# Down projection of both FFNs: which units use the seven-product form, where the last two units sit in SBUF, form and tail scheduling, and the path of the kept column blocks into the residual update

A Trainium2 kernel in raw Bass, reviewed for correctness before it was run.

## The reference

~~~python
import math
import jax, jax.numpy as jnp
from jax import lax
import numpy as np
D_MODEL = 2048
BATCH = 1
SEQ = 256
DEPTH = 1
CHUNK = 64
D_MIX = D_MODEL
D_LRU = D_MIX // 2
N_LRU_HEADS = 8
LRU_HEAD_DIM = D_LRU // N_LRU_HEADS
D_SC = D_MIX - D_LRU
N_SC_GROUPS = 16
SC_GROUP_DIM = D_SC // N_SC_GROUPS
LRU_CONV_W = 4
SC_CONV_W = 3
RG_C = 8.0
D_FF = 5632
EPS = 1e-6
D_IN = 2 * D_LRU + 3 * D_SC
kernel_name = "hybrid_rglru_shortconv_macaron_block"
def rmsnorm(x, g):
    xf = x.astype(jnp.float32)
    y = xf * lax.rsqrt(jnp.mean(xf * xf, axis=-1, keepdims=True) + EPS)
    return (y * g.astype(jnp.float32)).astype(x.dtype)
def swiglu(x, w_gate, w_up, w_down):
    return (jax.nn.silu(x @ w_gate) * (x @ w_up)) @ w_down
def causal_dwconv(x, w, b=None):
    k_w = w.shape[0]
    s = x.shape[1]
    xp = jnp.pad(x, ((0, 0), (k_w - 1, 0), (0, 0)))
    y = xp[:, 0:s] * w[0]
    for k in range(1, k_w):
        y = y + xp[:, k:k + s] * w[k]
    if b is not None:
        y = y + b
    return y
def rg_lru(x, w_r, b_r, w_i, b_i, lam):
    bsz, s, _ = x.shape
    xh = x.reshape(bsz, s, N_LRU_HEADS, LRU_HEAD_DIM)
    r = jax.nn.sigmoid(jnp.einsum('bshd,hde->bshe', xh, w_r) + b_r).reshape(bsz, s, D_LRU)
    i = jax.nn.sigmoid(jnp.einsum('bshd,hde->bshe', xh, w_i) + b_i).reshape(bsz, s, D_LRU)
    log_a = -RG_C * r.astype(jnp.float32) * jax.nn.softplus(-lam.astype(jnp.float32))
    a = jnp.exp(log_a)
    mult = jnp.sqrt(-jnp.expm1(2.0 * log_a))
    b = mult * (i.astype(jnp.float32) * x.astype(jnp.float32))
    def combine(left, right):
        a_l, b_l = left
        a_r, b_r_ = right
        return a_l * a_r, a_r * b_l + b_r_
    _, h = lax.associative_scan(combine, (a, b), axis=1)
    return h.astype(x.dtype)
def setup_inputs(seed: int = 0) -> dict:
    key = jax.random.key(seed)
    ks = jax.random.split(key, 32)
    f32 = jnp.float32
    def nrm(k, shape, fan_in):
        return jax.random.normal(k, shape, f32) * (fan_in ** -0.5)
    def gain(k, shape):
        return 1.0 + 0.05 * jax.random.normal(k, shape, f32)
    L = DEPTH
    u = jax.random.uniform(ks[20], (L, D_LRU), f32, 0.9, 0.999)
    a0 = u ** (1.0 / RG_C)
    lam = jnp.log(a0) - jnp.log1p(-a0)
    return {
        "x": jax.random.normal(ks[0], (BATCH, SEQ, D_MODEL), f32),
        "ffn1_pre_g": gain(ks[1], (L, D_MODEL)),
        "ffn1_w_gate": nrm(ks[2], (L, D_MODEL, D_FF), D_MODEL),
        "ffn1_w_up": nrm(ks[3], (L, D_MODEL, D_FF), D_MODEL),
        "ffn1_w_down": nrm(ks[4], (L, D_FF, D_MODEL), D_FF),
        "ffn1_post_g": gain(ks[5], (L, D_MODEL)),
        "mix_pre_g": gain(ks[6], (L, D_MODEL)),
        "w_in": nrm(ks[7], (L, D_MODEL, D_IN), D_MODEL),
        "lru_conv_w": nrm(ks[8], (L, LRU_CONV_W, D_LRU), LRU_CONV_W),
        "lru_conv_b": 0.01 * jax.random.normal(ks[9], (L, D_LRU), f32),
        "lru_w_r": nrm(ks[10], (L, N_LRU_HEADS, LRU_HEAD_DIM, LRU_HEAD_DIM), LRU_HEAD_DIM),
        "lru_b_r": 0.01 * jax.random.normal(ks[11], (L, N_LRU_HEADS, LRU_HEAD_DIM), f32),
        "lru_w_i": nrm(ks[12], (L, N_LRU_HEADS, LRU_HEAD_DIM, LRU_HEAD_DIM), LRU_HEAD_DIM),
        "lru_b_i": 0.01 * jax.random.normal(ks[13], (L, N_LRU_HEADS, LRU_HEAD_DIM), f32),
        "lru_lambda": lam,
        "sc_conv_w": nrm(ks[14], (L, SC_CONV_W, D_SC), SC_CONV_W),
        "w_out": nrm(ks[15], (L, D_MIX, D_MODEL), D_MIX),
        "mix_post_g": gain(ks[16], (L, D_MODEL)),
        "ffn2_pre_g": gain(ks[17], (L, D_MODEL)),
        "ffn2_w_gate": nrm(ks[18], (L, D_MODEL, D_FF), D_MODEL),
        "ffn2_w_up": nrm(ks[19], (L, D_MODEL, D_FF), D_MODEL),
        "ffn2_w_down": nrm(ks[21], (L, D_FF, D_MODEL), D_FF),
        "ffn2_post_g": gain(ks[22], (L, D_MODEL)),
    }
def reference(x, ffn1_pre_g, ffn1_w_gate, ffn1_w_up, ffn1_w_down, ffn1_post_g,
              mix_pre_g, w_in, lru_conv_w, lru_conv_b, lru_w_r, lru_b_r, lru_w_i, lru_b_i,
              lru_lambda, sc_conv_w, w_out, mix_post_g,
              ffn2_pre_g, ffn2_w_gate, ffn2_w_up, ffn2_w_down, ffn2_post_g):
    h = x
    for l in range(DEPTH):
        f = swiglu(rmsnorm(h, ffn1_pre_g[l]), ffn1_w_gate[l], ffn1_w_up[l], ffn1_w_down[l])
        h = h + 0.5 * rmsnorm(f, ffn1_post_g[l])
        u = rmsnorm(h, mix_pre_g[l])
        z = u @ w_in[l]
        o = np.cumsum([0, D_LRU, D_LRU, D_SC, D_SC, D_SC]).tolist()
        lru_x = z[..., o[0]:o[1]]
        lru_gate = z[..., o[1]:o[2]]
        sc_b = z[..., o[2]:o[3]]
        sc_c = z[..., o[3]:o[4]]
        sc_x = z[..., o[4]:o[5]]
        xc = causal_dwconv(lru_x, lru_conv_w[l], lru_conv_b[l])
        y_lru = rg_lru(xc, lru_w_r[l], lru_b_r[l], lru_w_i[l], lru_b_i[l], lru_lambda[l])
        y_lru = y_lru * jax.nn.gelu(lru_gate)
        y_sc = sc_b * causal_dwconv(sc_c * sc_x, sc_conv_w[l])
        y = jnp.concatenate([y_lru, y_sc], axis=-1) @ w_out[l]
        h = h + rmsnorm(y, mix_post_g[l])
        f = swiglu(rmsnorm(h, ffn2_pre_g[l]), ffn2_w_gate[l], ffn2_w_up[l], ffn2_w_down[l])
        h = h + 0.5 * rmsnorm(f, ffn2_post_g[l])
    return h
_drawn_inputs = setup_inputs
def setup_inputs(seed=0):
    import zlib
    import numpy as np
    out = dict(_drawn_inputs(seed))
    spreads = {}
    factors = {'lru_conv_b': 3.309, 'lru_b_r': 64.0, 'lru_b_i': 52.549, 'ffn2_post_g': 3.577}
    for name, (base, spread) in spreads.items():
        noise = np.random.default_rng([zlib.crc32(name.encode()), seed]).standard_normal(out[name].shape)
        drawn = base * np.exp(spread * noise) if base else spread * noise
        out[name] = __import__('jax').numpy.asarray(drawn.astype(out[name].dtype))
    for name, factor in factors.items():
        out[name] = (out[name] * factor).astype(out[name].dtype)
    return out
~~~

## The kernel before

This version passed the check below.

Parts that the change does not touch are left out, as marked.

~~~python
import concourse.bass as bass
from concourse import mybir
from contextlib import ExitStack
P = 128
TOK = 2
W = 512
GK = 2
SLOTS = 4
EPS = 1e-6
def hybrid_block_kernel(nc, x, f1_pre, f1_wg, f1_wu, f1_wd, f1_post, mix_pre, w_in, conv_w, conv_b,
                        w_r, b_r, w_i, b_i, lam, sc_w, w_out, mix_post, f2_pre, f2_wg, f2_wu, f2_wd,
                        f2_post, out):
    f32, f32r = mybir.dt.float32, mybir.dt.float32r
    ALU, ACT, AX = mybir.AluOpType, mybir.ActivationFunctionType, mybir.AxisListType
    ds = bass.ds
    D, F = f1_wg.shape[1], f1_wg.shape[2]
    DIN = w_in.shape[2]
    DL = lam.shape[1]
    HEADS = w_r.shape[1]
    TAPS_A, TAPS_B = conv_w.shape[1], sc_w.shape[1]
    T = TOK * P
    KD, KF = D // P, F // P
    MC = W // P
    NC = D // W
    FC = F // W
    JC = DL // W
    GP, GF = KD // GK, KF // GK
# ... lines 28 to 60 left out
    PAIRS = (FC - 1) // 2
    HALVES = 2 * PAIRS
    UNITS = HALVES * GP
    SEVEN = (0, 2, 4, 6)
    NS = len(SEVEN)
# ... lines 66 to 68 left out
    FORM, n_forms = {}, 0
    for p in range(GP):
        for name in (("D1", "S1", "S2", "S4") if p in SEVEN else ("D2", "D1")):
            FORM[p, name] = n_forms
            n_forms += 1
    FORM_END = n_forms
    FORM[0, "D2"] = n_forms
    n_forms += 1
    FORMS = [slice(FORM[p, name], FORM_END, 6) for p, name in ((0, "D1"), (1, "D1"), (1, "D2"), (0, "S1"), (0, "S2"), (0, "S4"))]
    FORMS.insert(1, slice(FORM[0, "D2"], n_forms))
    NF = len(FORMS)
    ROUNDS = TOK + 2 * TOK * PAIRS
    EVAC = 7
    assert FC == 2 * PAIRS + 1 and SEVEN == (0, 2, 4, 6) and NS % 2 == 0
    DU = GF - SLOTS
    DS = tuple(range(1, DU - 2, 2))
    ND = len(DS)
    N1, N5, N6, N7, N2, N4, N3, N8 = range(8)
    S1, S2, S4, D1 = range(4)
    assert GF == 22 and NC == 4 and ND == 8 and DS[-1] == DU - 3
    def lin(q, a, b):
        it, c = q
        return a * c + b if isinstance(it, int) else it * (2 * a) + (a * c + b)
    def rows(w):
        return w[0].rearrange("(k p) n -> p k n", p=P)
    ffn_w = {0: (rows(f1_wg), rows(f1_wu), rows(f1_wd)), 1: (rows(f2_wg), rows(f2_wu), rows(f2_wd))}
    w_in_v, w_out_v = rows(w_in), rows(w_out)
    x_v, out_v = rows(x), rows(out)
    keep = nc.dram_tensor("resid_keep", [P, TOK, D], f32, kind="Internal").ap()
    ctx = ExitStack()
    with ctx:
        def sb(name, shape, dt=f32):
            return ctx.enter_context(nc.sbuf_tensor(name, shape, dt))
        def sem(name):
            return ctx.enter_context(nc.semaphore(name))
        ring_at = (nc.sbuf_base + 31) // 32 * 32
        raw = sb("raw", [P, SLOTS, GK, W])
        w_hi = sb("w_hi", [P, SLOTS, GK, W], f32r)
        w_lo = sb("w_lo", [P, SLOTS, GK, W], f32r)
# ... lines 108 to 115 left out
        NB = 2 * KD + (TAPS_A + 4 + TAPS_B) * HEADS
# ... lines 117 to 146 left out
        act_x, o = at("act_x", [P, TOK, W], o)
        assert o <= 4 * KF * T
        def over(name, shape, dt, place):
            return nc.alloc_sbuf_tensor_at(name, shape, dt, offset=place)
        ring = 4 * SLOTS * GK * W
        resid_at = ring_at + 3 * ring + 2 * 4 * KD * T
        u_raw = [over(f"u_raw{n}", [P, 2, 4, W], f32, a) for n, a in enumerate((ring_at, resid_at))]
        u_lo = [over(f"u_lo{n}", [P, 2, 4, W], f32r, a) for n, a in enumerate((ring_at, resid_at))]
        u_hi = [over(f"u_hi{n}", [P, 2, 4, W], f32r, a) for n, a in enumerate((ring_at + 2 * ring, ring_at + ring))]
        t_hi = over("t_hi", [P, 3, W], f32r, resid_at + 4 * TOK * D)
        xT_at, gpost_at = ring_at + 3 * ring, resid_at + 4 * TOK * D
        xg = over("xg", [P, ND, 4, 2, P], f32r, xT_at)
        xg32 = over("xg32", [P, ND, 4, 2, P], f32, xT_at)
        unit_size = 4 * 4 * W
        d_places = [(resid_at, ring_at + ring), (ring_at, ring_at + 2 * ring),
                    (resid_at + unit_size, ring_at + ring + unit_size), (ring_at + unit_size, ring_at + 2 * ring + unit_size),
                    (xT_at, xT_at + unit_size), (xT_at + 2 * unit_size, xT_at + 3 * unit_size)]
        d_raw = [over(f"d_raw{n}", [P, 4, W], f32, a) for n, (a, _) in enumerate(d_places)]
        d_lo = [over(f"d_lo{n}", [P, 4, W], f32r, a) for n, (a, _) in enumerate(d_places)]
        d_hi = [over(f"d_hi{n}", [P, 4, W], f32r, a) for n, (_, a) in enumerate(d_places)]
        form_tmp = over("form_tmp", [P, 2, ND, P], f32, resid_at + unit_size)
        rest_of = over("rest_of", [P, TOK, 2, W], f32, region_at)
        dsum = over("dsum", [P, 3, W], f32, gpost_at)
        dsum_lo = over("dsum_lo", [P, 3, W], f32r, gpost_at)
        dsum_hi = over("dsum_hi", [P, 3, W], f32r, gpost_at + 4 * 3 * W)
        def d_place(p):
            return p % 4 if p < DU - 2 else p - (DU - 6)
        def kept(c):
            return (hid, hid_x)[c]
        def unit(ring_of, p):
            return ring_of[p % 4 // 2][:, p % 2]
        def half(q):
# ... lines 179 to 198 left out
        ps = ctx.enter_context(nc.psum_tensor("ps", [P, 8 * W], f32))
        XP, HD = 4, 6
        def bank(n, width=W, start=0):
            if isinstance(n, int):
                return ps[:, n * W + start:n * W + start + width]
            return ps[:, ds(n * W + start, width)]
        def columns(n, width=W):
            return slice(n * width, n * width + width) if isinstance(n, int) else ds(n * width, width)
        def part(t):
# ... lines 208 to 264 left out
        act_ready = sem("act_ready")
        pair_hid = sem("pair_hid")
        hT_out = sem("hT_out")
        x32_done = sem("x32_done")
        form_sum, form_hi, form_lo = sem("form_sum"), sem("form_hi"), sem("form_lo")
        resid_kept, resid_back = sem("resid_kept"), sem("resid_back")
        d_full = [sem(f"d_full{n}") for n in range(4)]
        d_hi_done, d_lo_done, d_used = sem("d_hi_done"), sem("d_lo_done"), sem("d_used")
        d_pair, d_sums = sem("d_pair"), sem("d_sums")
        dsum_hi_done, dsum_lo_done = sem("dsum_hi_done"), sem("dsum_lo_done")
        d_form, d_form_hi, d_form_lo = sem("d_form"), sem("d_form_hi"), sem("d_form_lo")
        n1_done, n1_out = sem("n1_done"), sem("n1_out")
        n6_done, n7_done = sem("n6_done"), sem("n7_done")
        rest_ready = sem("rest_ready")
        rest_added = sem("rest_added")
        def seven(q, p):
            return p in SEVEN and (q[1] > 0 or p > 0)
        def d_loaded(f, p):
            return 16 * (f * len(range(p % 4, DU, 4)) + p // 4 + 1)
        def d_count(f, p):
            return DU * f + p + 1
        def ds_count(f, p):
            return ND * f + DS.index(p) + 1
        def unit_count(f, q, p):
            return lin(q, GP, UNITS * f + p + 1)
        def seven_count(f, q, n):
            return lin(q, NS, NS * HALVES * f + n + 1 - (f + 1))
        def sums_count(f, q, n):
            return lin(q, 2 * NS, 2 * (NS * HALVES * f + n + 1 - (f + 1)))
        def raw_count(f, q, p):
            per = 32 if p in SEVEN else 16
# ... lines 296 to 302 left out
        BLOCKS = [(0, 0), (0, 1), (1, 0), (1, 1), (0, 2), (0, 3), (1, 2), (1, 3)]
        NBLK = len(BLOCKS)
        CONV_W, CONV_B, B_R, B_I, LAM, SC_W = (
            3 * KD + HEADS * n for n in (0, TAPS_A, TAPS_A + 1, TAPS_A + 2, TAPS_A + 3, TAPS_A + 4))
        HI_FIRST = ("split:0 hi:0 split:1 hi:1 split:2 split:3 hi:2 hi:3 split:4 hi:4 split:5 hi:5 "
                    "split:6 split:7 hi:6 hi:7")
        LO_FIRST = HI_FIRST.replace("hi", "lo")
        HI = ("square:0 split:0 hi:0 split:1 split:2 square:1 hi:1 split:3 hi:2 hi:3 split:4 hi:4 "
              "split:5 hi:5 split:6 split:7 hi:6 hi:7")
        LO = ("post:0 update:0 update:1 split:0 lo:0 split:1 post:1 split:2 update:2 lo:1 update:3 "
              "lo:2 update:4 lo:3 bank:0 update:5 split:4 lo:4 bank:1 update:6 lo:5 split:6 "
              "update:7 split:7 lo:6 lo:7")
        LO_REST = LO.replace("post:0", "rest:0 post:0").replace("split:1", "rest:1 split:1")
        POOL_SPLITS = ((), (3, 5), (3, 5))
        def order(steps):
            return [(what, int(n)) for what, n in (step.split(":") for step in steps.split())]
        PHASE = ("up1", "in", "up2")
        Z = [(kind, jc) for kinds in (("gate", "lru"), ("c", "x", "b")) for jc in range(JC) for kind in kinds]
        Z_COL = {kind: n * DL for n, kind in enumerate(("lru", "gate", "b", "c", "x"))}
        NZ = len(Z)
        Z_SCALE = {(q + 1, 3 if q else 5): q for q in range(NZ)}
        Z_TAKE = {(q + 2, 0): q for q in range(NZ - 1)}
# ... lines 325 to 327 left out
        Y_PART = {(6, 6): 0, (8, 0): 1, (8, 5): 2, (NZ, 5): 3}
        block = ctx.enter_context(nc.Block())
        @block.sync
        def _(sync):
            def load(pl, j, src):
# ... lines 333 to 335 left out
                sync.dma_start(raw[:, s], src).then_inc(raw_full[s], 16)
            def load_gain(g, first=0):
                sync.dma_start(gpost[:, first:], g[:, first:].broadcast_to([P, D - first])).then_inc(gpost_in, 16)
            def load_small_b():
# ... lines 340 to 352 left out
            def ffn(f):
                up, down = starts[f"up{f + 1}"], starts[f"down{f + 1}"]
                w_gate, w_up, w_down = ffn_w[f]
                for j in range(GP):
                    load_chunk(Place(up), w_gate, 0, [j])
                    for k in (X_LOADS[j] if f == 0 else ()):
                        t, c = BLOCKS[k]
                        sync.dma_start(resid[:, t, columns(c)], x_v[:, t, columns(c)]).then_inc(x_in[k], 16)
                if f == 0:
                    load_small_b()
                for j in range(GP):
                    load_chunk(Place(up + GP), w_up, 0, [j])
                    if f == 1 and j == 3:
                        sync.wait_ge(resid_new, 2 * NBLK)
                        sync.dma_start(keep, resid[:]).then_inc(resid_kept, 16)
                load_half(f, w_gate, (0, 0))
                with sync.Fori(0, PAIRS - 1) as it:
# ... lines 370 to 372 left out
                for j in range(GF):
# ... lines 374 to 378 left out
                    if j == 5:
                        sync.wait_ge(unit_used, unit_count(f, (0, HALVES - 1), 7))
                        load_gain((f1_post, f2_post)[f])
                pl = Place(down + GF)
                load_chunk(pl, w_down, 1, range(GF))
                for p in range(DU):
                    if p % 2 and p < 4:
                        sync.wait_ge(lo_ready, pl.count(GF - 4 + p))
                    elif p == 2:
                        sync.wait_ge(d_form, 8 * (f + 1))
                    elif p >= 4:
                        sync.wait_ge(d_used, d_count(f, p - 4))
                    sync.dma_start(d_raw[d_place(p)].rearrange("p (k n) c -> p k (n c)", k=GK),
                                   w_down[:, GK * p:GK * p + GK, 2 * W:4 * W]).then_inc(d_full[p % 4], 16)
                last = Place(down + 2 * GF)
                for j in range(2 * SLOTS):
                    if j == 2:
                        sync.wait_ge(d_used, d_count(f, DS[-1]))
                    if j < SLOTS:
                        sync.dma_start(raw[:, last.slot(j)], w_down[:, GK * (DU + j):GK * (DU + j) + GK, columns(2)]
                                       ).then_inc(raw_full[last.slot(j)], 16)
                    else:
                        load(last, j, w_down[:, GK * (DU + j - SLOTS):GK * (DU + j - SLOTS) + GK, columns(3)])
                    if j == SLOTS - 1:
                        load_gain((f1_post, f2_post)[f], 2 * W)
                        for t in range(TOK):
                            sync.dma_start(resid[:, t], keep[:, t] if f else x_v[:, t]).then_inc(resid_back, 16)
            def load_half(f, w, q):
                it, c = q
                for p in range(GP):
                    if q[1] == 0 and p < 4:
                        old = Place(starts[f"up{f + 1}"])
                        if p < 2:
                            sync.wait_ge(lo_ready, old.count(2 * GP - 3 + 2 * p))
                        elif p == 2:
                            sync.wait_ge(blk_sq, NBLK * (2 * f + 1))
                            if f:
                                sync.wait_ge(resid_kept, 16)
                    first = W + 2 * W * (c // 2)
                    def cols(b, n):
                        return (slice(first + b * W, first + b * W + n * W) if isinstance(it, int)
                                else ds(it * (2 * W) + (first + b * W), n * W))
                    raw_u = unit(u_raw, p)
                    if seven(q, p):
                        n = SEVEN.index(p)
                        if q[1] or n > 2:
                            sync.wait_ge(pair_used, seven_count(f, q, n - 2))
# ... lines 426 to 437 left out
            X_LOADS = ((0, 1), (2,), (3,), (4, 5, 6, 7), (), (), (), ())
            ffn(0)
            for q, (kind, jc) in enumerate(Z):
                if q == 1:
                    sync.wait_ge(fg_done, TOK * NC)
                    load_gain(mix_post)
                    sync.wait_ge(w_used, starts["in"])
# ... lines 445 to 451 left out
            for n in range(TOK * NC):
                t, c = n // NC, n % NC
                sync.wait_ge(resid_new, 2 * NBLK + n + 1)
                sync.dma_start(out_v[:, t, columns(c)], resid[:, t, columns(c)]).then_inc(stored, 16)
            sync.wait_ge(stored, 16 * TOK * NC)
        @block.gpsimd
# ... lines 458 to 525 left out
        def _(act):
            sc = nc.scalar
            act.dma_start(small_a[:], f1_pre[0].rearrange("(k p) -> k p", p=P)).then_inc(small_a_in, 16)
            act.wait_ge(pool_set, 1)
            sc.activation(act_g[:, 0, 0:1], power[:, 0:1], ACT.Copy).then_inc(table_in, 1)
            act.wait_ge(table_in, 1)
            def split(pl, j):
                s = pl.slot(j)
                act.wait_ge(raw_full[s], pl.loaded(j))
                if not pl.first(j):
                    act.wait_ge(w_used, pl.freed(j))
                sc.copy(w_hi[:, s], raw[:, s]).then_inc(hi_ready, 1)
            def bank_square(n, t, out=act_g):
                sc.activation(out[:, t], bank(n * 2 + t), ACT.Square,
# ... lines 540 to 576 left out
            def hidden_copy(f, r, src, first, t):
                act.wait_ge(hid_xp, r)
                tiles = slice(first, first + MC) if isinstance(first, int) else ds(first, MC)
                sc.copy(hT32[:, tiles, part(t)], bank(src).rearrange("p (m q) -> p m q", q=P)).then_inc(hT_out, 1)
            def pair_copy(f, q, n, src=XB):
                t, k = n // 2, n % 2
# ... lines 583 to 589 left out
            def form_hi_of(f, *ns):
                for n in ns:
                    act.wait_ge(form_sum, NF * f + n + 1)
                    sc.copy(xf[:, FORMS[n], 0], xf32[:, FORMS[n], 1]).then_inc(form_hi, 1)
            FORMS_AT = {GP + 5: (0, 1), GP + 6: (2,), GP + 7: (3,)}
            def first_chunks(f):
                pl = Place(starts[f"up{f + 1}"])
                for j in range(GP, 2 * GP):
                    if j < GP + 4:
                        block_squares(2 * f, j - GP)
                    if f == 0 and j == GP + 6:
                        act.wait_ge(lam_neg, 1)
                        sc.activation(soft[:, 1], soft[:, 0], ACT.Sigmoid).then_inc(lam_sig, 1)
                    split(pl, j)
                    form_hi_of(f, *FORMS_AT.get(j, ()))
# ... lines 605 to 608 left out
                for t in range(TOK):
                    sc.activation(act_g[:, t], bank(t), ACT.Silu, scale=rstd[:, 1, t:t + 1]).then_inc(silu_done, 1)
                half_hi(f, (0, 0), 1)
            def half_hi(f, q, p):
# ... lines 613 to 615 left out
                if seven(q, p):
                    act.wait_ge(pair_sum[SEVEN.index(p) % 2], pair_count(f, q, SEVEN.index(p)))
                sc.copy(unit(u_hi, p), unit(u_raw, p)).then_inc(unit_hi, 1)
            def sums_hi(f, q, p):
                n = SEVEN.index(p)
                if q[1] or n > 1:
                    act.wait_ge(unit_used, seven_used(f, q, n, 1))
                act.wait_ge(sums_done, sums_count(f, q, n))
                sc.copy(t_hi[:], tsum[:, (q[1] * NS + n) % 2]).then_inc(t_hi_done, 1)
            def m1_copy(f, q):
                it, c = q
# ... lines 627 to 631 left out
                else:
                    act.wait_ge(hid_xp, lin(q, TOK, ROUNDS * f))
                sc.copy(product(q, 0), bank(M1)).then_inc(m1_out, 1)
            def half_copy(f, q, n):
                if q[1] == 0 and n < TOK:
# ... lines 637 to 671 left out
            def hidden_hi(f, b):
                r = ROUNDS * f + (TOK if b == 0 else TOK + 2 * TOK * ((b + 1) // 2))
                act.wait_ge(hT_out, r)
                tiles = slice(MC * b, MC * b + MC)
                sc.copy(hT_hi[:, tiles], hT32[:, tiles]).then_inc(hT_hi_done, 1)
            def summed_chunks(g0, n_groups, hook):
                with act.Fori(0, NC - 1) as it:
# ... lines 679 to 685 left out
            def ffn(f):
# ... lines 687 to 694 left out
                for j in range(GF):
                    if j == 0:
                        act.wait_ge(unit_used, unit_count(f, (0, HALVES - 1), 6))
                    if j == 2:
                        act.wait_ge(unit_used, unit_count(f, (0, HALVES - 1), 7))
                    if j == GP:
                        for n in range(2 * TOK):
                            pair_copy(f, (0, HALVES), n, M5 + n)
                    split(Place(down), j)
                    if j % 2 == 0 and j // 2 + 2 < FC:
                        hidden_hi(f, j // 2 + 2)
                for j in range(GF):
                    if j == GP:
                        act.wait_ge(w_used, Place(down).count(GF - 1))
                        for t in range(TOK):
                            bank_square(0, t, kept(0))
                    split(Place(down + GF), j)
                    if 3 <= j < 11 and j % 2:
                        form_hi_of_down(f, (j - 3) // 2)
                down_hi(f, 0)
                down_hi(f, 1)
                act.wait_ge(w_used, Place(down + GF).count(GF - 1))
                for t in range(TOK):
                    bank_square(1, t, kept(1))
                for p in DS:
                    down_hi(f, p + 1)
                    down_sums_hi(f, p)
                    down_hi(f, p + 2)
                    if p == DS[-1]:
                        act.wait_ge(n1_done, f + 1)
                        sc.copy(rest_of[:, 0, 0], bank(N1)).then_inc(n1_out, 1)
                last = Place(down + 2 * GF)
                for j in range(2 * SLOTS):
                    split(last, j)
                for t in range(TOK):
                    act.wait_ge(rest_added, 2 * TOK * f + t + 1)
                    bank_square(2, t)
            def form_hi_of_down(f, n):
                act.wait_ge(d_form, 8 * f + 2 * n + 2)
                sc.copy(xg[:, :, n, 0], xg32[:, :, n, 1]).then_inc(d_form_hi, 1)
            def down_hi(f, p):
                n = d_place(p)
                act.wait_ge(d_full[p % 4], d_loaded(f, p))
                if p < 4:
                    old = Place(starts[f"down{f + 1}"] + GF)
                    act.wait_ge(w_used, old.count(GF - 3 + p // 2 * 2))
                elif p == DU - 1:
                    act.wait_ge(d_used, d_count(f, DS[-1]))
                if p in DS:
                    act.wait_ge(d_pair, ds_count(f, p))
                sc.copy(d_hi[n][:], d_raw[n][:]).then_inc(d_hi_done, 1)
            def down_sums_hi(f, p):
                act.wait_ge(d_sums, 2 * ds_count(f, p))
                if p > DS[0]:
                    act.wait_ge(d_used, d_count(f, p - 2))
                sc.copy(dsum_hi[:], dsum[:]).then_inc(dsum_hi_done, 1)
            def z_scale(q):
                act.wait_ge(w_used, starts["in"] + GP * (q + 1))
                if q:
                    act.wait_ge(z_xp, q)
                else:
                    act.wait_ge(rstd_pre, 2)
                for t in range(TOK):
                    sc.activation(hid[:, t], bank(2 * (q % 2) + t), ACT.Copy, scale=rstd[:, 1, t:t + 1]
                                  ).then_inc(z_out, 1)
            def z_take(q):
# ... lines 761 to 764 left out
                for h in range(2):
                    src = bank(XP + h).rearrange("p (m q) -> p m q", q=T)
                    dst = slice(2 * h, 2 * h + 2)
                    if kind == "gate":
                        sc.activation(gl[jc][:, dst], src, ACT.Gelu_apprx_tanh).then_inc(z_taken, 1)
                    elif kind == "lru":
                        sc.copy(xpad[:, dst, pad:], src).then_inc(z_taken, 1)
                    else:
                        sc.copy(cc[:, dst], src).then_inc(z_taken, 1)
            def gates(jc, what, ms):
                for m in ms:
# ... lines 776 to 783 left out
                    elif what == "exp":
                        act.wait_ge(head_sig, hd + 1)
                        sc.activation(aa[:, m], rr[:, m], ACT.Exp, scale=sp8n[:, hd:hd + 1]).then_inc(a_done, 1)
                    else:
                        act.wait_ge(a_done, hd + 1)
                        sc.activation(rr[:, m], rr[:, m], ACT.Tanh, scale=sp4[:, hd:hd + 1]).then_inc(tanh_done, 1)
                if what == "root":
                    act.wait_ge(tanh_done, MC * (jc + 1))
                    sc.activation(bb[:], rr[:], ACT.Sqrt).then_inc(sqrt_done, 1)
            GATES = {}
            for jc in range(JC):
# ... lines 795 to 801 left out
            def mixer_steps(q, j):
# ... lines 803 to 810 left out
                if (q, j) in Y_PART:
                    n = Y_PART[q, j]
                    act.wait_ge(y_ready, n + 1)
                    sc.copy(hT_hi[:, MC * n:MC * n + MC, :], yy[:]).then_inc(y_hi, 1)
            ffn(0)
            hand_over(1)
# ... lines 817 to 828 left out
        def _(dve):
            ve = nc.vector
            steps = [0]
            def chain(ins):
                steps[0] += 1
                ins.then_inc(step, 1)
                dve.wait_ge(step, steps[0])
            def split(pl, j):
                s = pl.slot(j)
                dve.wait_ge(hi_ready, pl.count(j))
                ve.tensor_tensor(w_lo[:, s], raw[:, s], w_hi[:, s].bitcast(f32), ALU.subtract
                                 ).then_inc(lo_ready, 1)
            def gain_bank(d, n, t):
                dve.wait_ge(sq_done, n * TOK + (TOK * NC * d + t + 1))
                dve.wait_ge(gpost_in, 16 * ((1, 3, 4)[d] + (d != 1 and n >= 2)))
                out = kept(n)[:, t] if d != 1 and n < 2 else bank(n * 2 + t)
                ve.tensor_tensor(out, bank(n * 2 + t), gpost[:, columns(n)], ALU.mult).then_inc(fg_done, 1)
            def post_norm(d, t):
                k = 1 if d == 1 else 4
                dve.wait_ge(sq_done, TOK * NC * d + TOK * (NC - 1) + t + 1)
                ve.reduce_sum(tot[:, 0, t:t + 1], sums[:, 0, t], axis=AX.X).then_inc(tot_post, 1)
                dve.wait_ge(tot_post, TOK * d + t + 1)
                ve.tensor_scalar(mean[:, 0, t:t + 1], tot[:, 0, t:t + 1], k / D, k * EPS, ALU.mult, ALU.add
                                 ).then_inc(mean_post, 1)
            def update(d, n, t, c):
                dve.wait_ge(rstd_post, TOK * d + t + 1)
                if d != 1:
                    dve.wait_ge(resid_back, 32 * (d // 2 + 1))
                dve.wait_ge(fg_done, TOK * NC * d + TOK * c + t + 1)
                ve.scalar_tensor_tensor(out=resid[:, t, columns(c)], in0=kept(c)[:, t] if d != 1 and c < 2 else bank(2 * c + t),
                                        scalar=rstd[:, 0, t:t + 1], in1=resid[:, t, columns(c)],
                                        op0=ALU.mult, op1=ALU.add).then_inc(resid_new, 1)
            def block_lo(r, k):
                t, c = BLOCKS[k]
                dve.wait_ge(blk_hi, NBLK * r + k + 1)
                for m in range(MC):
                    f = MC * c + m
                    ins = ve.scalar_tensor_tensor(out=xT_lo[:, f, part(t)], in0=bank(2 * c + t, P, m * P),
                                                  scalar=cst[:, r * KD + f:r * KD + f + 1],
                                                  in1=xT_hi[:, f, part(t)].bitcast(f32),
                                                  op0=ALU.mult, op1=ALU.subtract)
                ins.then_inc(blk_lo, 1)
            def hand_over(r):
                pl = Place(starts[PHASE[r]])
                for what, n in order((LO_FIRST, LO_REST, LO)[r]):
                    if what == "split":
                        if n - 1 in POOL_SPLITS[r]:
                            dve.wait_ge(lo_ready, pl.count(n - 1))
# ... lines 877 to 915 left out
            FORMS_AT = {GP + 5: (0, 1), GP + 6: (2,), GP + 7: (3,)}
# ... lines 917 to 925 left out
            def half_lo(f, q, p):
                dve.wait_ge(unit_hi, unit_count(f, q, p))
                if seven(q, p):
                    dve.wait_ge(sums_done, sums_count(f, q, SEVEN.index(p)))
                ve.tensor_tensor(unit(u_lo, p), unit(u_raw, p), unit(u_hi, p).bitcast(f32), ALU.subtract
                                 ).then_inc(unit_lo, 1)
# ... lines 932 to 1013 left out
            def ffn(f):
# ... lines 1015 to 1029 left out
                for j in range(GF):
                    if j == 0:
                        bank_sums(f, last, range(2))
                    if j == 1:
                        bank_sums(f, last, range(2, EVAC))
                    if j == 2:
                        pair_hidden(f, last, 0)
                        pair_hidden(f, last, 1)
                    split(Place(down), j)
                    if j % 2 == 0 and j // 2 + 2 < FC:
                        hidden_lo(f, j // 2 + 2)
                for j in range(GF):
                    if j == GP + 2:
                        for t in range(TOK):
                            gain_bank(2 * f, 0, t)
                    split(Place(down + GF), j)
                    if 2 <= j < 10:
                        down_form(f, j - 2)
                    elif 12 <= j < 16:
                        down_form_lo(f, j - 12)
                down_lo(f, 0)
                down_pair(f, DS[0])
                for t in range(TOK):
                    gain_bank(2 * f, 1, t)
                for p in DS:
                    down_sums(f, p)
                    down_lo(f, p)
                    down_sums_lo(f, p)
                    down_lo(f, p + 1)
                    if p < DS[-1]:
                        down_pair(f, p + 2)
                down_rest(f)
                down_lo(f, DU - 1)
                last = Place(down + 2 * GF)
                for j in range(2 * SLOTS):
                    split(last, j)
                for t in range(TOK):
                    add_rest(f, t, 2)
                for t in range(TOK):
                    gain_bank(2 * f, 2, t)
            def down_form(f, n):
                def tile(k, t):
                    first = GK * DS[0] + k
                    return hT_all[:, :, first:first + 2 * GK * (ND - 1) + 1:2 * GK, part(t)].bitcast(f32)
                if n:
                    dve.wait_ge(d_form, 8 * f + n)
                if n % 2:
                    ins = ve.tensor_tensor(xg32[:, :, n // 2, 1], form_tmp[:, 0], form_tmp[:, 1], ALU.add)
                elif n // 2 == S1:
                    ins = ve.tensor_tensor(form_tmp[:], tile(1, 1), tile(0, 1), ALU.add)
                elif n // 2 == S2:
                    ins = ve.tensor_tensor(form_tmp[:], form_tmp[:], tile(1, 0), ALU.subtract)
                elif n // 2 == S4:
# ... lines 1083 to 1085 left out
                ins.then_inc(d_form, 1)
            def down_form_lo(f, n):
                dve.wait_ge(d_form_hi, 4 * f + n + 1)
                ve.tensor_tensor(xg[:, :, n, 1], xg32[:, :, n, 1], xg[:, :, n, 0].bitcast(f32), ALU.subtract
                                 ).then_inc(d_form_lo, 1)
            def down_lo(f, p):
                n = d_place(p)
                dve.wait_ge(d_hi_done, d_count(f, p))
                if p in DS:
                    dve.wait_ge(d_sums, 2 * ds_count(f, p))
                ve.tensor_tensor(d_lo[n][:], d_raw[n][:], d_hi[n][:].bitcast(f32), ALU.subtract).then_inc(d_lo_done, 1)
            def down_pair(f, p):
                b = d_raw[d_place(p)]
                dve.wait_ge(d_full[p % 4], d_loaded(f, p))
                ve.tensor_tensor(b[:, B12], b[:, B11], b[:, B12], ALU.add).then_inc(d_pair, 1)
            def down_sums(f, p):
                b = d_raw[d_place(p)]
                dve.wait_ge(d_pair, ds_count(f, p))
                if p > DS[0]:
                    dve.wait_ge(d_used, d_count(f, p - 2))
                else:
                    dve.wait_ge(fg_done, TOK * NC * 2 * f + 2 * TOK)
                ve.tensor_tensor(dsum[:, U2], b[:, B12], b[:, B22], ALU.subtract).then_inc(d_sums, 1)
                dve.wait_ge(d_sums, 2 * ds_count(f, p) - 1)
# ... lines 1110 to 1114 left out
            def down_rest(f):
                n11, n12, n21, n22 = (rest_of[:, t, n] for t in range(TOK) for n in range(2))
                dve.wait_ge(n1_out, f + 1)
                dve.wait_ge(n6_done, f + 1)
                ve.tensor_tensor(n12, bank(N6), n11, ALU.add).then_inc(rest_ready, 1)
                dve.wait_ge(n7_done, f + 1)
                dve.wait_ge(rest_ready, 4 * f + 1)
                ve.tensor_tensor(n21, n12, bank(N7), ALU.subtract).then_inc(rest_ready, 1)
                ve.tensor_tensor(n12, bank(N5), n12, ALU.subtract).then_inc(rest_ready, 1)
                dve.wait_ge(rest_ready, 4 * f + 2)
                ve.tensor_tensor(n22, bank(N5), n21, ALU.subtract).then_inc(rest_ready, 1)
            def add_rest(f, t, c):
                pl = Place(starts[f"down{f + 1}"] + 2 * GF)
                dve.wait_ge(rest_ready, 4 * (f + 1))
                if c == 2:
                    dve.wait_ge(w_used, pl.count(SLOTS - 1))
                elif t == 0:
                    dve.wait_ge(tok0_done, (2 + NC) * f + 2)
                else:
                    dve.wait_ge(w_used, pl.count(2 * SLOTS - 1))
                ve.tensor_tensor(bank(2 * c + t), bank(2 * c + t), rest_of[:, t, c - 2], ALU.add).then_inc(rest_added, 1)
            def softplus(what):
                s, q, neg, w, w2 = (soft[:, n] for n in range(5))
# ... lines 1138 to 1175 left out
            def lru_conv(jc, m):
                hd = jc * MC + m
                dve.wait_ge(z_taken, 2 * Z.index(("lru", jc)) + 2)
                if jc:
                    dve.wait_ge(head_mm, MC * jc)
# ... lines 1181 to 1217 left out
            def short_conv(jc, m):
                ft = jc * MC + m
                dve.wait_ge(z_taken, 2 * Z.index(("x", jc)) + 2)
                dve.wait_ge(y_ready, 2 + jc)
                conv(yc, m, pad + 1 - TAPS_B, TAPS_B, SC_W + ft, None)
            LRU_CONV = {(Z.index(("lru", jc)) + 2, 1 + m): (jc, m) for jc in range(JC) for m in range(MC)}
            LRU = {(5, 0): (0, "ix"),
# ... lines 1225 to 1227 left out
            SHORT = {(7, 7): ((0, 0),), (8, 0): ((0, 1),), (8, 1): ((0, 2),), (8, 2): ((0, 3),),
# ... lines 1229 to 1268 left out
        def _(pe):
# ... lines 1270 to 1474 left out
            def down_unit(f, p):
# ... lines 1476 to 1479 left out
                def plain(n, x1, b1, x2, b2):
                    three(bank(n), x1, *b1, p == 0, False)
                    return three(bank(n), x2, *b2, False, False)
                pe.wait_ge(d_lo_done, d_count(f, p))
                if p not in DS:
                    plain(N8, a21, b12, a22, b22)
                    plain(N2, a11, b11, a12, b21)
                    plain(N3, a11, b12, a12, b22)
                    plain(N4, a21, b11, a22, b21).then_inc(d_used, 1)
                    return
                first = p == DS[0]
# ... lines 1491 to 1494 left out
                if first:
                    pe.wait_ge(fg_done, TOK * NC * 2 * f + TOK)
                last = three(bank(N1), a11, *b11, first, end)
                if end:
                    last.then_inc(n1_done, 1)
                three(bank(N2), a12, *b21, False, False)
                if first:
# ... lines 1502 to 1504 left out
                if first:
                    pe.wait_ge(fg_done, TOK * NC * 2 * f + 2 * TOK)
                pe.wait_ge(dsum_lo_done, ds_count(f, p))
                last = three(bank(N6), form(S2), *sum_of(U2), first, end)
# ... lines 1509 to 1511 left out
                if end:
                    last.then_inc(n7_done, 1)
                three(bank(N4), a22, *sum_of(V4), False, False).then_inc(d_used, 1)
            def down_last(f, pl, r):
                for j in range(SLOTS):
# ... lines 1517 to 1552 left out
            HEADS_AT = {(Z.index(("lru", jc)) + dq, j): (jc, ms) for jc in range(JC)
# ... lines 1554 to 1585 left out
_INS = ["x", "ffn1_pre_g", "ffn1_w_gate", "ffn1_w_up", "ffn1_w_down", "ffn1_post_g", "mix_pre_g", "w_in",
        "lru_conv_w", "lru_conv_b", "lru_w_r", "lru_b_r", "lru_w_i", "lru_b_i", "lru_lambda", "sc_conv_w",
        "w_out", "mix_post_g", "ffn2_pre_g", "ffn2_w_gate", "ffn2_w_up", "ffn2_w_down", "ffn2_post_g"]
def kernel(**inputs):
# ... lines 1590 to 1595 left out
    for name in _INS:
        a = _np.ascontiguousarray(inputs[name])
        arrays[f"in_{name}"] = a
        args.append(nc.dram_tensor(f"in_{name}", a.shape, _mybir.dt.from_np(a.dtype), kind="ExternalInput").ap())
    shape = tuple(inputs["x"].shape)
    args.append(nc.dram_tensor("out_0", shape, _mybir.dt.float32, kind="ExternalOutput").ap())
# ... lines 1602 to 1605 left out
~~~

## The change

The seven-product units of the down projection move from the odd indices 1..15 to the even indices 2..16, so that two plain units run first and the linear forms can be spread more thinly over the second column chunk. Units 16 and 17 leave the `xg` area, which is now needed until unit 16, and take parts of the hidden buffer whose tiles are already consumed. The first four of the eight splits of the last four units come before the recombination of the products. ScalarE copies the two kept column blocks back into PSUM banks 0–3, so that every residual update reads its first operand from PSUM.

~~~diff
--- before.py
+++ after.py
@@ -80,13 +80,13 @@
     ROUNDS = TOK + 2 * TOK * PAIRS
     EVAC = 7
     assert FC == 2 * PAIRS + 1 and SEVEN == (0, 2, 4, 6) and NS % 2 == 0
     DU = GF - SLOTS
-    DS = tuple(range(1, DU - 2, 2))
+    DS = tuple(range(2, DU, 2))
     ND = len(DS)
     N1, N5, N6, N7, N2, N4, N3, N8 = range(8)
     S1, S2, S4, D1 = range(4)
-    assert GF == 22 and NC == 4 and ND == 8 and DS[-1] == DU - 3
+    assert GF == 22 and NC == 4 and ND == 8 and DS[-1] == DU - 2
     def lin(q, a, b):
         it, c = q
         return a * c + b if isinstance(it, int) else it * (2 * a) + (a * c + b)
     def rows(w):
@@ -159,9 +159,10 @@
         xg32 = over("xg32", [P, ND, 4, 2, P], f32, xT_at)
         unit_size = 4 * 4 * W
         d_places = [(resid_at, ring_at + ring), (ring_at, ring_at + 2 * ring),
                     (resid_at + unit_size, ring_at + ring + unit_size), (ring_at + unit_size, ring_at + 2 * ring + unit_size),
-                    (xT_at, xT_at + unit_size), (xT_at + 2 * unit_size, xT_at + 3 * unit_size)]
+                    (region_at + unit_size, region_at + 2 * unit_size),
+                    (region_at + 4 * KF * T, region_at + 4 * KF * T + unit_size)]
         d_raw = [over(f"d_raw{n}", [P, 4, W], f32, a) for n, (a, _) in enumerate(d_places)]
         d_lo = [over(f"d_lo{n}", [P, 4, W], f32r, a) for n, (a, _) in enumerate(d_places)]
         d_hi = [over(f"d_hi{n}", [P, 4, W], f32r, a) for n, (_, a) in enumerate(d_places)]
         form_tmp = over("form_tmp", [P, 2, ND, P], f32, resid_at + unit_size)
@@ -276,8 +277,9 @@
         n1_done, n1_out = sem("n1_done"), sem("n1_out")
         n6_done, n7_done = sem("n6_done"), sem("n7_done")
         rest_ready = sem("rest_ready")
         rest_added = sem("rest_added")
+        kept_out = sem("kept_out")
         def seven(q, p):
             return p in SEVEN and (q[1] > 0 or p > 0)
         def d_loaded(f, p):
             return 16 * (f * len(range(p % 4, DU, 4)) + p // 4 + 1)
@@ -392,18 +394,19 @@
                                    w_down[:, GK * p:GK * p + GK, 2 * W:4 * W]).then_inc(d_full[p % 4], 16)
                 last = Place(down + 2 * GF)
                 for j in range(2 * SLOTS):
                     if j == 2:
-                        sync.wait_ge(d_used, d_count(f, DS[-1]))
+                        sync.wait_ge(d_used, d_count(f, DU - 3))
                     if j < SLOTS:
                         sync.dma_start(raw[:, last.slot(j)], w_down[:, GK * (DU + j):GK * (DU + j) + GK, columns(2)]
                                        ).then_inc(raw_full[last.slot(j)], 16)
                     else:
                         load(last, j, w_down[:, GK * (DU + j - SLOTS):GK * (DU + j - SLOTS) + GK, columns(3)])
                     if j == SLOTS - 1:
-                        load_gain((f1_post, f2_post)[f], 2 * W)
                         for t in range(TOK):
                             sync.dma_start(resid[:, t], keep[:, t] if f else x_v[:, t]).then_inc(resid_back, 16)
+                        sync.wait_ge(d_used, d_count(f, DS[-1]))
+                        load_gain((f1_post, f2_post)[f], 2 * W)
             def load_half(f, w, q):
                 it, c = q
                 for p in range(GP):
                     if q[1] == 0 and p < 4:
@@ -708,25 +711,33 @@
                         act.wait_ge(w_used, Place(down).count(GF - 1))
                         for t in range(TOK):
                             bank_square(0, t, kept(0))
                     split(Place(down + GF), j)
-                    if 3 <= j < 11 and j % 2:
-                        form_hi_of_down(f, (j - 3) // 2)
+                    if j in (6, 9, 12, 15):
+                        form_hi_of_down(f, j // 3 - 2)
                 down_hi(f, 0)
                 down_hi(f, 1)
                 act.wait_ge(w_used, Place(down + GF).count(GF - 1))
                 for t in range(TOK):
                     bank_square(1, t, kept(1))
+                down_hi(f, 2)
                 for p in DS:
                     down_hi(f, p + 1)
                     down_sums_hi(f, p)
-                    down_hi(f, p + 2)
-                    if p == DS[-1]:
-                        act.wait_ge(n1_done, f + 1)
-                        sc.copy(rest_of[:, 0, 0], bank(N1)).then_inc(n1_out, 1)
+                    if p < DS[-1]:
+                        down_hi(f, p + 2)
                 last = Place(down + 2 * GF)
-                for j in range(2 * SLOTS):
+                for j in range(SLOTS):
                     split(last, j)
+                act.wait_ge(n1_done, f + 1)
+                sc.copy(rest_of[:, 0, 0], bank(N1)).then_inc(n1_out, 1)
+                for j in range(SLOTS, 2 * SLOTS):
+                    split(last, j)
+                act.wait_ge(rest_ready, 4 * (f + 1))
+                for c in range(2):
+                    act.wait_ge(fg_done, TOK * NC * 2 * f + TOK * (c + 1))
+                    for t in range(TOK):
+                        sc.copy(bank(2 * c + t), kept(c)[:, t]).then_inc(kept_out, 1)
                 for t in range(TOK):
                     act.wait_ge(rest_added, 2 * TOK * f + t + 1)
                     bank_square(2, t)
             def form_hi_of_down(f, n):
@@ -737,10 +748,8 @@
                 act.wait_ge(d_full[p % 4], d_loaded(f, p))
                 if p < 4:
                     old = Place(starts[f"down{f + 1}"] + GF)
                     act.wait_ge(w_used, old.count(GF - 3 + p // 2 * 2))
-                elif p == DU - 1:
-                    act.wait_ge(d_used, d_count(f, DS[-1]))
                 if p in DS:
                     act.wait_ge(d_pair, ds_count(f, p))
                 sc.copy(d_hi[n][:], d_raw[n][:]).then_inc(d_hi_done, 1)
             def down_sums_hi(f, p):
@@ -853,10 +862,12 @@
             def update(d, n, t, c):
                 dve.wait_ge(rstd_post, TOK * d + t + 1)
                 if d != 1:
                     dve.wait_ge(resid_back, 32 * (d // 2 + 1))
+                    if c < 2:
+                        dve.wait_ge(kept_out, 2 * TOK * (d // 2) + TOK * c + t + 1)
                 dve.wait_ge(fg_done, TOK * NC * d + TOK * c + t + 1)
-                ve.scalar_tensor_tensor(out=resid[:, t, columns(c)], in0=kept(c)[:, t] if d != 1 and c < 2 else bank(2 * c + t),
+                ve.scalar_tensor_tensor(out=resid[:, t, columns(c)], in0=bank(2 * c + t),
                                         scalar=rstd[:, 0, t:t + 1], in1=resid[:, t, columns(c)],
                                         op0=ALU.mult, op1=ALU.add).then_inc(resid_new, 1)
             def block_lo(r, k):
                 t, c = BLOCKS[k]
@@ -1042,27 +1053,29 @@
                     if j == GP + 2:
                         for t in range(TOK):
                             gain_bank(2 * f, 0, t)
                     split(Place(down + GF), j)
-                    if 2 <= j < 10:
-                        down_form(f, j - 2)
-                    elif 12 <= j < 16:
-                        down_form_lo(f, j - 12)
+                    if j in (2, 3, 5, 6, 8, 9, 11, 12):
+                        down_form(f, (2, 3, 5, 6, 8, 9, 11, 12).index(j))
+                    elif j in (7, 13, 16, 18):
+                        down_form_lo(f, (7, 13, 16, 18).index(j))
                 down_lo(f, 0)
-                down_pair(f, DS[0])
+                down_lo(f, 1)
                 for t in range(TOK):
                     gain_bank(2 * f, 1, t)
+                down_pair(f, DS[0])
                 for p in DS:
                     down_sums(f, p)
                     down_lo(f, p)
                     down_sums_lo(f, p)
                     down_lo(f, p + 1)
                     if p < DS[-1]:
                         down_pair(f, p + 2)
+                last = Place(down + 2 * GF)
+                for j in range(SLOTS):
+                    split(last, j)
                 down_rest(f)
-                down_lo(f, DU - 1)
-                last = Place(down + 2 * GF)
-                for j in range(2 * SLOTS):
+                for j in range(SLOTS, 2 * SLOTS):
                     split(last, j)
                 for t in range(TOK):
                     add_rest(f, t, 2)
                 for t in range(TOK):
~~~

## The check

The check is the build for the chip, then a run in the instruction-level simulator with its race detector on. The run must end, and the outputs must be finite and agree with the reference within bounds. The ways it can end:

A. it passes
B. a data race: two accesses to the same memory (SBUF, PSUM or DRAM) that nothing orders, a PSUM bank conflict among them
C. a semaphore race: a wait that different increments can meet, or an increment or clear that is not ordered with a wait and can change what the wait sees
D. deadlock or hang: instructions wait on each other for ever, whether the build finds the cycle, the simulator stops, or the run times out
E. NaN or inf turns up in an output or on the way
F. wrong values: finite, but they differ from the reference by more than the check allows
G. a read of memory that was never written or still holds another tile's data, or an access out of bounds
H. the build refuses the kernel: no space, an operand or instruction that the hardware rules do not allow, or a check of the builder such as low-precision accumulation
I. the chip stops the program with an error

## The review, before the run

**Unit set and forms.** `DS = tuple(range(2, DU, 2))` with DU = 18 gives 2, 4, …, 16, so ND = 8 and both asserts hold.
- `tile(k, t)` starts at 4 + k with step 4 and 8 entries. That is k-tiles 4, 8, …, 32 for k = 0 and 5, 9, …, 33 for k = 1, matching units 2..16.
- Banks 4–7 still start at `p == 0`. Unit 1 is now plain and only accumulates.
- Banks 0–3 start at `p == DS[0]`, after the `fg_done` waits.

**New places (least trust).** Places 4 and 5 move to `region_at`. The declaration of the hidden buffer is not shown. `hT_all[:, :, …]` has two planes, and 4·KF·T = 45056 bytes is one plane, so `region_at + 4 * KF * T` reads as the start of the second plane. One k-tile takes 1024 bytes and `unit_size` is 8192, or eight tiles (four units).
- `rest_of` covers units 0–3.
- Place 4 raw covers units 4–7, and its hi covers units 8–11. The load of 16 waits for `d_used` of unit 12.
- Place 5 covers units 0–7 of the other plane. The load of 17 waits for unit 13.
- Units 13–21 read tiles 26–43, which nothing overlaps. The forms were read from the hidden buffer during chunk 1.
- If `region_at` were the second plane, place 5 would land on a foreign buffer. This is the main residual risk.

**Ring and resid reuse.**
- Raw slots 0–1 were last used by unit 13, which sync has already waited for before loading 17.
- Raw slots 2–3 were last used by 15, covered by `d_count(f, DU - 3)`.
- The hi places in `w_hi` and `w_lo` (units 12–15) are covered through `raw_full`.
- `resid` was last used by unit 14, before the `resid_back` loads.
- `gpost` holds `dsum` and `dsum_hi` until unit 16. `load_gain(..., 2 * W)` now sits behind `d_count(f, DS[-1])`.
- `xg` is no longer overwritten, so dropping the `p == DU - 1` wait is sound.

**Orders and counts.** ScalarE issues `down_hi` as 0, 1, 2, then 3, 4, …, 15, 16, 17. VectorE issues `down_lo` as 0, 1, then 2, 3, …, 16, 17. That is 18 each, in index order, as `d_count` assumes. `down_hi(2)` waits for `d_pair`, which follows `gain_bank(2 * f, 1, t)`. That needs only the squares ScalarE issued earlier, so there is no cycle.

**Form schedule.**
- VectorE finishes form pairs at j = 3, 6, 9, 12. ScalarE asks at 6, 9, 12, 15.
- The lo steps at 7, 13, 16, 18 follow those.
- VectorE's `split(7)` needs ScalarE's `split(7)`, which comes after the hi form at 6.
- The lo step at 7 overwrites only form 0's sum. The visible later forms work through `form_tmp`.

**Tail.** ScalarE does splits 0–3, the N1 copy, splits 4–7, then waits `rest_ready`. VectorE does splits 0–3, `down_rest`, then splits 4–7. The N1 copy needs unit 16 only. VectorE's `down_rest` does not depend on ScalarE's later splits. Sync's wait for unit 16 does not depend on loads j ≥ 4. No deadlock.

**Kept blocks in PSUM.**
- Banks 0–3 hold N1, N5, N6, N7. ScalarE writes them after `rest_ready >= 4 * (f + 1)`, when all four products have been read. TensorE is then on banks 4–7.
- `fg_done` of 2 and 4 past the base orders the kept reads after the gain.
- `kept_out` rises four per FFN, c outer and t inner. The wait `2 * TOK * (d // 2) + TOK * c + t + 1` gives 1..4, then 5..8. One engine increments it.
- The next transpose into bank 2c + t needs the block's `resid_new`, which comes after the update has read that bank.
- The update has one PSUM tensor input. The copy is fp32 and exact.

**Mixer.** Its buffers share the region, but their visible guard is `w_used` at `starts["in"]`, after units 16 and 17. The Pool code is not shown.

Chances: A 0.79, B 0.09, C 0.01, D 0.03, E 0.01, F 0.03, G 0.02, H 0.02, I 0.00.
Forecast: A.

## The result

The version passed the check. It also gave the right result on a Trainium2 chip.

## An earlier try

An earlier version of this change failed with a data race:

~~~text
RaceCondition: Single-core race (core 0)
WRITE(gpost) without proper synchronization with prior op READ(dsum_hi_88) which is DVE instruction #476, but this WRITE is only synchronized with DVE instructions through #471. The current op is SDMA packets on HWDGE queue of SP (qSPDynamicHW) engines 0,1,2,3,4,5,6,7,8,9,10,11,12,13,14,15 (#257 on engine 0).
Prior Instruction I-4339 : DVE TensorTensor wait:S[dsum_hi_done]>=8 out=[dt.float32r@dsum_lo_87_set:[[1536, 128], [1, 1536]]] in=[dt.float32@dsum_86_set:[[1536, 128], [1, 1536]], dt.float32@dsum_hi_88_set:[[1536, 128], [1, 1536]]] op=AluOpType.subtract  update:S[dsum_lo_done]++1
Current Instruction I-576 :  SP DMACopy out=[dt.float32@gpost_set+1024:[[2048, 128], [1, 1024]]] in=[dt.float32@in_ffn1_post_g_set+1024:[[0, 128], [1, 1024]]] queue=qSPDynamicHW mode=Copy oob_is_err=True cce_op=AluOpType.bypass single_packet=False ant_dge_precooked=True  update:S[gpost_in]+=16
~~~

From that version to this one:

~~~diff
--- before.py
+++ after.py
@@ -396,21 +396,22 @@
                 for j in range(2 * SLOTS):
                     if j == 2:
                         sync.wait_ge(d_used, d_count(f, DU - 3))
                     if j < SLOTS:
                         sync.dma_start(raw[:, last.slot(j)], w_down[:, GK * (DU + j):GK * (DU + j) + GK, columns(2)]
                                        ).then_inc(raw_full[last.slot(j)], 16)
                     else:
                         load(last, j, w_down[:, GK * (DU + j - SLOTS):GK * (DU + j - SLOTS) + GK, columns(3)])
                     if j == SLOTS - 1:
-                        load_gain((f1_post, f2_post)[f], 2 * W)
                         for t in range(TOK):
                             sync.dma_start(resid[:, t], keep[:, t] if f else x_v[:, t]).then_inc(resid_back, 16)
+                        sync.wait_ge(d_used, d_count(f, DS[-1]))
+                        load_gain((f1_post, f2_post)[f], 2 * W)
             def load_half(f, w, q):
                 it, c = q
                 for p in range(GP):
                     if q[1] == 0 and p < 4:
                         old = Place(starts[f"up{f + 1}"])
                         if p < 2:
                             sync.wait_ge(lo_ready, old.count(2 * GP - 3 + 2 * p))
                         elif p == 2:
                             sync.wait_ge(blk_sq, NBLK * (2 * f + 1))
~~~

## Which parts matter

Each of these was run through the same check:

- the change without its part at lines 396 to 406 (from `sync.wait_ge(d_used, d_count(f, DS[-1]))`) of the kernel before: passed the check
- the change without its part at lines 722 to 742 (from `down_hi(f, p + 2)`) of the kernel before: was refused by the build ("IndexError: list index out of range /   line 528, in hybrid_block_kernel: @block.scalar /   line 819, in _: ffn(0)")

## Why

**`gpost` and the sums.** `dsum` sits at `gpost_at` and spans 3·W = 1536 floats. `dsum_hi` follows it from float 1536. `load_gain(..., 2 * W)` writes floats 1024 to 2047, so it covers the end of `dsum` and the start of `dsum_hi`.

Before the change the wait at `j == 2` used `DS[-1]`, which equalled `DU - 3` = 15. One wait guarded raw slots 2–3, `resid` and the gain. The change moves the last seven-product unit to 16, so these needs part: raw slots 2–3 need unit 15, `resid` needs unit 14, the gain needs unit 16.

The earlier try relaxed the wait to `d_count(f, DU - 3)` and left the gain load unguarded against unit 16. The race detector named that overlap: `WRITE(gpost)` against a read of `dsum_hi` by a subtract that waits `S[dsum_hi_done]>=8`. With ND = 8, the eighth seven-product unit of the first FFN is unit 16.

The passing version puts `sync.wait_ge(d_used, d_count(f, DS[-1]))` just before the gain load. TensorE runs `pe.wait_ge(dsum_lo_done, ds_count(f, p))` before the first product shown that uses the sums, and raises `d_used` on the unit's last matmul. The count 17 (first FFN) therefore follows both VectorE's read and TensorE's reads.

The run without this part also passed. It restores the wait on `DS[-1]` at `j == 2`, which now means unit 16 and still precedes the gain load. A wait on unit 16 before the gain load is what the earlier try lacked; the later position lets raw slots 2–3 and `resid` load sooner.

**The end of the unit loop.** Unit 16 is now the last entry of `DS`, so `p + 2` reaches 18. `d_place(18)` is 18 − 12 = 6, and `d_places` has six entries, 0 to 5. The guard `if p < DS[-1]:` stops this. The run without that part was refused with `IndexError: list index out of range`, which fits. That refusal came at build, so it tests nothing else in the part.

**Places 4 and 5.** `xg` takes 32768 bytes, exactly the four 8192-byte blocks of the old places. Entries 6 and 7, now units 14 and 16, lay under the old hi block of unit 17. If `region_at` is the start of the hidden buffer's first plane, the new places cover tiles 8–23 of one plane and 0–15 of the next, units 4–11 and 0–7. The load of 16 waits for unit 12 and that of 17 for unit 13, through `d_count(f, p - 4)`. Keeping the old place while dropping the `p == DU - 1` wait would have let ScalarE overwrite a form that unit 16 still reads (not run).

**Kept blocks in banks 0–3.** These banks hold N1, N5, N6 and N7. ScalarE copies N1 out before it waits `rest_ready >= 4 * (f + 1)`, which follows VectorE's last read of the other three. Only then does it write `kept(c)` there. Waiting for `rest_ready` before the N1 copy would hang, since `down_rest` waits for `n1_out` (not run). `kept_out` rises four times per FFN, so `update` waits for 1..4 and then 5..8.

**Forms.** VectorE completes the sums at j = 3, 6, 9, 12; ScalarE takes them at 6, 9, 12, 15; the lo steps follow at 7, 13, 16, 18. The first lo step now overwrites the S1 sum in place before S4 and D1 are built. The bodies of those two are partly left out; the correct output shows that they do not depend damagingly on that sum.

**Not settled.** The new places, the form schedule and the PSUM copies have no run with only that part left out. For them the evidence is the passing check and the reading above. The declaration of the hidden buffer, most of the TensorE code and the Pool code are left out.

## On a chip

The version also gave the right result on a Trainium2 chip, so no difference between simulator and chip showed up in that run. A right result does not cover every timing: by the Trainium skill's "PSUM — Partial Sum Buffer", two engines on one bank and quadrant at once can return wrong data, near the edge of the overlap even without an error. The orders in the code, such as `rest_ready` before the copies into banks 0–3, are what rule this out.

## The review in hindsight

The forecast of A was right. The step that decided it is "`gpost` holds `dsum` and `dsum_hi` until unit 16. `load_gain(..., 2 * W)` now sits behind `d_count(f, DS[-1])`." That is exactly the pair the earlier try raced on. The review also separated units 13, 15 and 16 for the different buffers instead of treating the two `d_used` waits as one.

It gave the least trust to the places at `region_at`, with the counts that cover them; no run shown tests those places alone. One sentence was firmer than the printed code allows: "The next transpose into bank 2c + t needs the block's `resid_new`". The TensorE lines that would show this are left out, so it should have been marked as inferred.

## What to carry to other kernels

When the last index of a special set moves, list every buffer that its old wait guarded and find the last user of each again: one wait may have served several buffers only because two indices were equal. Before relaxing such a wait, check aliases by byte range; here a gain vector shared its bytes with scratch sums, and the earlier try raced there. Check look-ahead calls such as `p + 2` against the new last index, since the build with one part left out here ran off the end of a list.
